# A change to a kernel

A Trainium2 kernel in raw Bass. Each change is traced through the code before it is run; then its result is given, and at the end why.

## The inputs

From the reference program:

~~~python
D_MODEL = 1024
BATCH = 1
SEQ = 512
DEPTH = 2
D_FF = 4 * D_MODEL
EPS = 1e-6
NEG_BIG = -1e30
M_HEADS = 4
M_DIM = D_MODEL // 16
M_WIDTH = M_HEADS * M_DIM
M_CONV = 4
M_CHUNK = 128
A_HEADS = 4
A_DIM = D_MODEL // 16
A_WIDTH = A_HEADS * 2 * A_DIM
ROT_DIM = A_DIM // 4
ROPE_THETA = 500000.0
Q_BLOCK = 128
H_HEADS = 4
H_DK = D_MODEL // 16
H_DV = D_MODEL // 16
H_WIDTH = H_HEADS * H_DV
H_CHUNK = 64
D_MIX = M_WIDTH + A_WIDTH + H_WIDTH
M_COLS = 4 * M_WIDTH + 2 * M_HEADS
A_COLS = 3 * A_WIDTH
H_COLS = 4 * H_WIDTH
D_IN = M_COLS + A_COLS + H_COLS
N_A_LAYERS = DEPTH // 2
N_B_LAYERS = DEPTH - N_A_LAYERS
D_FF_2 = ((8 * D_MODEL // 3 + 255) // 256) * 256
N_FFN_PER_LAYER = 2
POOL_WINDOWS = (2, 4, 8, 16)
POOL_GROUPS = len(POOL_WINDOWS)
POOL_GROUP_DIM = D_MODEL // POOL_GROUPS
ATTN_GROUPS = ((128, 1), (512, 4), (2048, 16))
N_ATTN_GROUPS = len(ATTN_GROUPS)
HEAD_DIM = 64
HEADS_PER_GROUP = D_MODEL // (2 * HEAD_DIM)
O_WIDTH = HEADS_PER_GROUP * HEAD_DIM
def setup_inputs(seed=0):
    out = dict(first_inputs(seed))
    for name, value in second_inputs(seed + 1).items():
        if name != "x":
            out[name + "_2"] = value
    return out
def setup_inputs(seed=0):
    import zlib
    import numpy as np
    out = dict(_drawn_inputs(seed))
    spreads = {}
    factors = {'mlstm_norm_g': 22.603,
     'diff_q_norm_g': 4.649,
     'diff_k_norm_g': 4.394,
     'diff_subln_g': 4.06,
     'hgrn_lb_param': 2.904,
     'hgrn_norm_g': 24.03,
     'kv_norm_gain_2': 61.357,
     'norm2_g': 2.84,
     'pool_scale_2': 23.56,
     'norm_gain_2': 4.376}
    for name, (base, spread) in spreads.items():
        noise = np.random.default_rng([zlib.crc32(name.encode()), seed]).standard_normal(out[name].shape)
        drawn = base * np.exp(spread * noise) if base else spread * noise
        out[name] = __import__('jax').numpy.asarray(drawn.astype(out[name].dtype))
    for name, factor in factors.items():
        out[name] = (out[name] * factor).astype(out[name].dtype)
    return out
~~~

## The kernel

This version passes the check below. Parts that the changes do not touch are left out, as marked.

~~~python
import math
from collections import namedtuple
import numpy as np
import concourse.bass as bass
from concourse import mybir
F32 = mybir.dt.float32
F32R = mybir.dt.float32r
BF16 = mybir.dt.bfloat16
U8 = mybir.dt.uint8
I32 = mybir.dt.int32
ALU = mybir.AluOpType
ACT = mybir.ActivationFunctionType
AX = mybir.AxisListType
P = 128
D = 1024
T = 512
DEPTH = 2
KC = D // P
HD = 64
# ... lines 20 to 29 left out
SLOT = 2048
# ... lines 31 to 88 left out
TILE = T * 4
# ... lines 90 to 92 left out
XL_AT = XH_AT + KC * TILE
BIG_AT = XL_AT + KC * TILE
# ... lines 95 to 98 left out
    out, first = {}, 0
    def add(name, count, nk, tiles, evac, norm=False):
# ... lines 101 to 128 left out
PHASES = phases()
UNITS = [ph for ph in PHASES.values() for _ in range(ph.count)]
NARROW = ("gates", "in_n", "in_ah", "out", "q", "o")
def first_banks():
    at, before, last, base = [], [], {}, 4
    for u, ph in enumerate(UNITS):
        narrow = ph.name.rstrip("01") in NARROW
        base = (base + 2) % (4 if narrow else 6)
        at.append(base)
        before.append(last.get(base))
# ... lines 139 to 146 stand in the diff
    def __init__(self, nc, name, values):
        self.handle, self.n, self.name, self.values = nc.alloc_semaphore(name), 0, name, values
    def tick(self, *event, by=1):
        self.n += by
        if event:
            self.values[(self.name, event)] = self.n
        return self.handle
    def __getitem__(self, event):
        return self.values.get((self.name, event if isinstance(event, tuple) else (event,)))
# ... lines 156 to 163 left out
    def wait_ge(self, signal, value):
        if self.counting:
            return
        if self.through.get(signal.name, 0) < value:
            self.through[signal.name] = value
            self.e.wait_ge(signal.handle, value)
# ... lines 170 to 179 left out
    for i, _ in enumerate(steps):
# ... lines 181 to 186 left out
    for i, _ in enumerate(steps):
# ... lines 188 to 191 left out
    for i, _ in enumerate(steps):
# ... lines 193 to 195 left out
    for _ in steps:
# ... lines 197 to 207 left out
class Kernel:
    def __init__(self, nc, dram):
        self.nc, self.dram, self.values, self.signals = nc, dram, {}, []
        at = nc.alloc_sbuf_tensor_at
        self.raw = [at(f"raw{s}", [P, SLOT], F32, offset=RING_AT + s * SLOT * 4) for s in range(2)]
        self.whi = [at(f"whi{s}", [P, SLOT], F32R, offset=RING_AT + (2 + s) * SLOT * 4) for s in range(2)]
        self.wlo = [at(f"wlo{s}", [P, SLOT], F32R, offset=RING_AT + (4 + s) * SLOT * 4) for s in range(2)]
        self.x = at("x", [P, KC, T], F32, offset=X_AT)
        self.xh = at("xh", [P, KC, T], F32R, offset=XH_AT)
        self.xl = at("xl", [P, KC, T], F32R, offset=XL_AT)
        self.scr = at("scr", [P, 2 * KC, T], F32, offset=XH_AT)
        self.u = at("u", [P, U_TILES, T], F32, offset=BIG_AT)
        self.mh = at("mh", [P, KC, T], F32R, offset=BIG_AT + 28 * TILE)
        self.ml = at("ml", [P, KC, T], F32R, offset=BIG_AT + 36 * TILE)
        self.spare = at("spare", [P, 2 * KC, T], F32, offset=BIG_AT + 28 * TILE)
        self.ah = at("ah", [P, 16, T], F32R, offset=BIG_AT)
        self.al = at("al", [P, 16, T], F32R, offset=BIG_AT + 16 * TILE)
        self.al2 = at("al2", [P, 12, T], F32R, offset=BIG_AT + 12 * TILE)
        self.f_own = at("f", [P, KC, T], F32, offset=BIG_AT + 26 * TILE)
# ... lines 227 to 232 stand in the diff
        self.ones = self.keep("ones", [P, P], F32)
        self.cols = self.keep("cols", [P, N_ROWS], F32)
        self.rs = self.keep("rs", [P, T], F32)
        self.sqacc = self.keep("sqacc", [P, T], F32)
        self.ta = [self.keep(f"ta{i}", [P, T], F32) for i in range(2)]
# ... lines 238 to 240 left out
        self.freq = self.keep("freq", [P, 1], F32)
        self.gate_b = self.keep("gate_b", [4, 4], F32)
        self.lb = self.keep("lb", [P, 8], F32)
        self.tiny = self.keep("tiny", [P, 64], F32)
        assert self.small <= END, self.small - END
# ... lines 246 to 251 stand in the diff
        self.norm_pe, self.norm_v, self.norm_a = self.new_signal("norm_product"), self.new_signal("norm_vector"), self.new_signal("norm_root")
        self.start_pe, self.start_v = self.new_signal("start_turned"), self.new_signal("start_vector")
        self.counts, self.spilled = self.new_signal("counts_landed"), self.new_signal("spilled")
        self.reloaded = [self.new_signal(f"reloaded{j}") for j in range(6)]
        self.out_pe, self.out_a, self.stored = self.new_signal("out_turned"), self.new_signal("out_copied"), self.new_signal("stored")
        self.m_pe, self.m_v, self.m_a = self.new_signal("mlstm_product"), self.new_signal("mlstm_vector"), self.new_signal("mlstm_curve")
        self.h_pe, self.h_v, self.h_a = self.new_signal("hgrn_product"), self.new_signal("hgrn_vector"), self.new_signal("hgrn_curve")
        self.d_pe, self.d_v, self.d_a = self.new_signal("diff_product"), self.new_signal("diff_vector"), self.new_signal("diff_curve")
        self.d_landed = self.new_signal("diff_tables_landed")
        self.dh_pe, self.dh_v, self.dh_a = [[self.new_signal(f"heads{n}_{what}") for n in range(2)] for what in ("product", "vector", "curve")]
        self.b_pe, self.b_v, self.b_a = [[self.new_signal(f"dilated{n}_{what}") for n in range(2)] for what in ("product", "vector", "curve")]
        self.r_landed, self.r_v, self.r_a = self.new_signal("positions_landed"), self.new_signal("rotary_vector"), self.new_signal("rotary_curve")
        self.w_landed = self.new_signal("weight_rows_landed")
        self.w_pe, self.w_v, self.w_a = self.new_signal("weight_product"), self.new_signal("weight_vector"), self.new_signal("weight_curve")
    def new_signal(self, name):
        self.signals.append(Signal(self.nc, name, self.values))
        return self.signals[-1]
# ... lines 269 to 283 left out
    def operand(self, name, j, k):
        if name.startswith("down"):
            return self.ah[:, k, :], self.al[:, k, :]
        if name.startswith("back"):
            return self.ah[:, k, :], self.al2[:, k, :]
        if name.startswith("out") or name.startswith("gateupc"):
            return self.mh[:, k, :], self.ml[:, k, :]
        if name == "pool_group":
            return self.mh[:, 2 * j + k, :], self.ml[:, 2 * j + k, :]
        if name == "o":
            return self.oh[:, k, :], self.ol[:, k, :]
        return self.xh[:, k, :], self.xl[:, k, :]
# ... lines 296 to 314 left out
    def sources(self, ph, j):
# ... lines 316 to 326 left out
        if name.startswith("down"):
            return self.halves(d["w_down"][int(name[4])], ph.nk, P, int(name[5]) * F1_GROUPS[0] * P, j * P)
        if name.startswith("back"):
            l, i = divmod("abcd".index(name[4]), 2)
            return self.halves(d["ffn_w_down_2"][l, i], ph.nk, P, int(name[5]) * F2_GROUPS[0] * P, j * P)
        if name == "pool_group":
            return self.halves(d["pool_w_group_2"][0][j], 2, 2 * P, 0, 0)
        table = {"pool_in": d["pool_w_in_2"][0], "pool_out": d["pool_w_out_2"][0], "k": d["w_k_2"], "v": d["w_v_2"],
# ... lines 335 to 375 stand in the diff
                raw, hi, lo = [w[slot][:, 0:n].rearrange("p (k s n) -> p k s n", s=2, n=P)[:, :, t, :] for w in (self.raw, self.whi, self.wlo)]
                g.e.tensor_tensor(lo, raw, hi.bitcast(F32), ALU.subtract).then_inc(self.lo_made.tick(u, t), 1)
            self.lo_made.tick(u, by=0)
            return
        g.e.tensor_tensor(self.wlo[slot][:, 0:n], self.raw[slot][:, 0:n], self.whi[slot][:, 0:n].bitcast(F32),
                          ALU.subtract).then_inc(self.lo_made.tick(u), 1)
    def pe_operand(self, name, j, k):
        pe = self.pe
        if name.startswith("out"):
            l = int(name[3])
            if k < 2:
                pe.wait_ge(self.m_v, self.m_v["mixed", l, k])
            elif k < 6:
                n = (k - 2) % 2
                pe.wait_ge(self.dh_v[n], self.dh_v[n]["mixed", l, k - 2])
            else:
                pe.wait_ge(self.h_v, self.h_v["mixed", l, k - 6])
        elif name == "pool_group":
            pe.wait_ge(self.part_v, self.part_v[name, 2 * j + k])
        elif name == "o":
            pe.wait_ge(self.w_v, self.w_v["o", k])
        elif self.part_v[name, k]:
            pe.wait_ge(self.part_v, self.part_v[name, k])
# ... lines 399 to 407 stand in the diff
            if name.startswith("out") and j < 2:
                l = int(name[3])
                pe.wait_ge(self.h_v, self.h_v["mixed", l, 1])
                if j == 1:
# ... lines 412 to 418 stand in the diff
                    cut = slice(k * HD, k * HD + HD)
                    pe.e.matmul(bank[0:HD, :], hi[:, cut], self.xh[:, k, :], start=k == 0, stop=False)
                    pe.e.matmul(bank[0:HD, :], hi[:, cut], self.xl[:, k, :], start=False, stop=False)
                    last = pe.e.matmul(bank[0:HD, :], lo[:, cut], self.xh[:, k, :], start=False, stop=k == KC - 1)
                last.then_inc(self.tile_done.tick(u), 1)
                yield
                self.unit = u + 1
# ... lines 426 to 428 left out
            w, count = ph.tiles * P, 0
            for t, k in chunks:
# ... lines 431 to 434 left out
                if t:
                    pe.wait_ge(self.lo_made, self.lo_made[u])
                    if last_there is not None:
                        pe.wait_ge(self.tile_read, self.tile_read[last_there])
                xh, xl = self.operand(name, j, k)
# ... lines 440 to 442 left out
                if k == ks[-1]:
                    last.then_inc(self.tile_done.tick(u, t), 1)
                    if t == ph.tiles - 1:
                        self.tile_done.tick(u, by=0)
                count += 1
                if name.startswith("in_ah") and 1 <= j <= 4:
                    if count == 6:
                        self.pe_partner(int(name[5]), j - 1)
                    elif count == (11 if j < 4 else 10):
                        self.pe_head_sums(int(name[5]), j - 1)
                    elif count == 14 and j == 4:
# ... lines 454 to 460 stand in the diff
                self.pe_sum()
# ... lines 462 to 467 stand in the diff
        pe.wait_ge(self.norm_v, self.norm_v["rs", n - 1])
        for b in range(NB):
            self.mm(col[:, b:b + 1], self.sqacc[:, b * P:b * P + P], self.ones[:, 0:1], b == 0, False)
        pe.wait_ge(self.part_a, self.part_a["last square", n])
# ... lines 472 to 475 left out
    def pe_sum(self):
        pe, n, col = self.pe, self.norms, self.bank[6]
        if n in POOL_SUMS:
            pe.wait_ge(self.part_g, self.part_g["sum", n])
        else:
            pe.wait_ge(self.part_v, self.part_v["sum", n])
        if n:
            pe.wait_ge(self.norm_v, self.norm_v["rs", n - 1])
        for b in range(NB):
            last = self.mm(col[:, b:b + 1], self.sqacc[:, b * P:b * P + P], self.ones[:, 0:1], b == 0, b == NB - 1)
        last.then_inc(self.norm_pe.tick("sum", n), 1)
# ... lines 487 to 493 left out
    def dve_norm(self):
        v, n = self.v, self.norms
        self.dve_factors()
        v.e.tensor_copy(self.rs[:], self.bank[7][:]).then_inc(self.norm_v.tick("rs", n), 1)
# ... lines 498 to 510 left out
            v.wait_ge(self.norm_pe, self.norm_pe["sum", self.norms - 1])
        v.e.memset(self.sqacc[:], 0.0).then_inc(self.part_v.tick(), 1)
        self.cleared = self.part_v.n
    def dve_dense(self, name):
        ph = PHASES[name]
# ... lines 516 to 524 stand in the diff
                    elif step == (13 if j < 4 else 12):
                        self.dve_head_sums(int(name[5]), j - 1)
                    elif step == 15 and j == 4:
                        self.dve_head_means(int(name[5]))
                elif name.startswith("in_ah") and j == 5:
                    if step == 2:
                        self.dve_head_inverses(int(name[5]))
# ... lines 532 to 538 stand in the diff
                self.unit = u + 1
                continue
            for t in range(tiles):
                self.v.wait_ge(self.tile_done, self.tile_done[(u, t) if ph.tiles else u])
                read = self.tile_read.tick(u, t)
                self.dve_tile(ph, j, t, self.bank[FIRST_BANK[u] + t], read)
            self.tile_read.tick(u, by=0)
            self.unit = u + 1
    def dve_tile(self, ph, j, t, bank, read):
        v, name, evac, u = self.v, ph.name, ph.evac, ph.first + j
# ... lines 549 to 553 left out
        elif evac in ("scaled", "keys", "values", "queries", "pooled"):
# ... lines 555 to 558 left out
        elif evac in ("residual", "residual_last"):
            x = self.x[:, jj, :]
            v.e.tensor_tensor(x, bank[:], x, ALU.add).then_inc(read, 1)
            if evac == "residual_last":
                self.dve_square(key, jj)
                v.wait_ge(self.part_a, self.part_a["hi", u, t])
                v.e.scalar_tensor_tensor(self.xl[:, jj, :], x, self.gain(SPLIT_GAIN[name], jj), self.xh[:, jj, :].bitcast(F32),
                                         ALU.mult, ALU.subtract).then_inc(self.part_v.tick(CONSUMER[name], jj), 1)
        elif evac == "relu":
            self.dve_rs()
            v.e.scalar_tensor_tensor(self.ta[t][:], bank[:], 0.0, self.rs[:], ALU.max, ALU.mult).then_inc(read, 1)
            v.wait_ge(self.part_a, self.part_a["hi", u, t])
            v.e.tensor_tensor(self.al[:, jj, :], self.tb[t][:], self.ah[:, jj, :].bitcast(F32),
                              ALU.subtract).then_inc(self.part_v.tick(CONSUMER[name], jj), 1)
        elif evac == "swiglu":
# ... lines 574 to 578 left out
            if t == 1:
                v.wait_ge(self.tile_read, self.tile_read[u, 1])
# ... lines 581 to 583 left out
                v.wait_ge(self.part_a, self.part_a["hi", u])
                v.e.tensor_tensor(self.al2[:, j, :], r[:], self.ah[:, j, :].bitcast(F32),
                                  ALU.subtract).then_inc(self.part_v.tick(CONSUMER[name], j), 1)
        elif evac == "grouped":
            if j:
                v.wait_ge(self.part_a, self.part_a["hi", u - 1, t])
                v.wait_ge(self.part_v, self.part_v[CONSUMER[name], jj - 2])
            v.e.tensor_scalar(self.ta[t][:], bank[:], self.gain(R_POOL, jj), None, ALU.mult).then_inc(read, 1)
            v.wait_ge(self.part_a, self.part_a["hi", u, t])
            v.wait_ge(self.tile_read, self.tile_read[u, t])
            v.e.tensor_tensor(self.xl[:, jj, :], self.ta[t][:], self.xh[:, jj, :].bitcast(F32),
                              ALU.subtract).then_inc(self.part_v.tick(CONSUMER[name], jj), 1)
        else:
            dst = self.f(name)[:, jj, :]
            if evac.startswith("f_add"):
                v.e.tensor_tensor(dst, bank[:], dst, ALU.add).then_inc(read, 1)
            else:
                v.e.tensor_copy(dst, bank[:]).then_inc(read, 1)
# ... lines 602 to 613 left out
    def dve_pooled(self, ph, j, t):
        v, u = self.v, ph.first + j
        src, s = self.u[:, 2 * j + t, :], [self.u[:, 8 + 2 * t, :], self.u[:, 9 + 2 * t, :]]
        own = src
        v.wait_ge(self.tile_read, self.tile_read[u, t])
        if j:
            v.wait_ge(self.part_a, self.part_a["hi", u - 1, t])
            v.wait_ge(self.part_v, self.part_v["pool_group", 2 * j - 2 + t])
        w, n = 1, 0
        while w < POOL_WINDOWS[j]:
            dst = s[n % 2]
            v.e.tensor_copy(dst[:, 0:w], src[:, 0:w])
            v.e.tensor_tensor(dst[:, w:T], src[:, w:T], src[:, 0:T - w], ALU.add).then_inc(self.part_v.tick(), 1)
            v.wait_ge(self.part_v, self.part_v.n)
            src = dst
            w *= 2
            n += 1
        dst = s[n % 2]
        v.wait_ge(self.counts, self.counts["all"])
        v.e.tensor_tensor(dst, src, self.u[:, 14 + j, :], ALU.mult).then_inc(self.part_v.tick(), 1)
        v.wait_ge(self.part_v, self.part_v.n)
        v.e.tensor_tensor(dst, dst, own, ALU.subtract).then_inc(self.part_v.tick("window", u, t), 1)
        v.wait_ge(self.part_v, self.part_v.n)
        v.wait_ge(self.part_a, self.part_a["hi", u, t])
        v.e.tensor_tensor(self.ml[:, 2 * j + t, :], dst, self.mh[:, 2 * j + t, :].bitcast(F32),
                          ALU.subtract).then_inc(self.part_v.tick("pool_group", 2 * j + t), 1)
    def act_norm(self):
        a, n = self.a, self.norms
        a.wait_ge(self.norm_v, self.norm_v["mean", n])
        a.e.activation(self.tiny[:, 4:8], self.tiny[:, 0:4], ACT.Sqrt).then_inc(self.norm_a.tick("root", n), 1)
        self.norms += 1
    def act_dense(self, name):
# ... lines 646 to 657 stand in the diff
                self.act_tile(ph, j, t)
            self.unit = u + 1
    def act_tile(self, ph, j, t):
        a, name, evac, u = self.a, ph.name, ph.evac, ph.first + j
        jj = j * ph.tiles + t
        if name.startswith("in_ah") and j < 4:
# ... lines 664 to 667 left out
            a.e.activation(self.turn_parts()[3][t], self.bank[FIRST_BANK[u] + t][:], ACT.Square).then_inc(self.d_a.tick("square", l, j, t), 1)
        elif evac == "residual_last":
            x = self.x[:, jj, :]
            a.wait_ge(self.tile_read, self.tile_read[u, t])
            self.act_square(x, u, t, jj)
            a.e.activation(self.xh[:, jj, :], x, ACT.Copy, scale=self.gain(SPLIT_GAIN[name], jj)).then_inc(self.part_a.tick("hi", u, t), 1)
        elif evac in ("f_last", "f_add_last"):
            a.wait_ge(self.tile_read, self.tile_read[u, t])
# ... lines 676 to 678 left out
        elif evac == "relu":
            if j:
                a.wait_ge(self.part_v, self.part_v[CONSUMER[name], jj - 2])
            a.wait_ge(self.tile_read, self.tile_read[u, t])
            a.e.activation(self.tb[t][:], self.ta[t][:], ACT.Square).then_inc(self.part_a.tick("square", u, t), 1)
            a.wait_ge(self.part_a, self.part_a["square", u, t])
            a.e.activation(self.ah[:, jj, :], self.tb[t][:], ACT.Copy).then_inc(self.part_a.tick("hi", u, t), 1)
        elif evac == "swiglu":
            if t == 0:
                a.wait_ge(self.tile_read, self.tile_read[u, 0])
# ... lines 689 to 691 left out
            else:
                a.wait_ge(self.part_v, self.part_v["gated", u])
                a.e.activation(self.ah[:, j, :], self.ta[1][:], ACT.Copy).then_inc(self.part_a.tick("hi", u), 1)
        elif evac == "pooled":
            n = len(bin(POOL_WINDOWS[j])) - 3
            a.wait_ge(self.part_v, self.part_v["window", u, t])
            a.e.activation(self.mh[:, 2 * j + t, :], self.u[:, 8 + 2 * t + n % 2, :], ACT.Copy).then_inc(self.part_a.tick("hi", u, t), 1)
        elif evac == "grouped":
            a.wait_ge(self.tile_read, self.tile_read[u, t])
            a.e.activation(self.xh[:, jj, :], self.ta[t][:], ACT.Copy).then_inc(self.part_a.tick("hi", u, t), 1)
        elif evac in ("keys", "values") and t == 0 and u > PHASES["k"].first:
            self.act_spill(2 * (u - 1 - PHASES["k"].first))
        elif evac == "queries" and t == 0:
            for tile in (2 * j, 12 + 2 * j):
                a.e.dma_start(self.qkv[:, 12 + tile:14 + tile, :],
                              self.dram["kv"][tile:tile + 2].rearrange("j p t -> p j t")).then_inc(self.reloaded[j].tick("all", by=16), 16)
    def act_square(self, src, u, t, jj):
        a = self.a
        if jj:
            a.wait_ge(self.part_v, self.part_v[("added", u, t - 1) if t else ("added", u - 1, UNITS[u - 1].tiles - 1)])
        a.e.activation(self.tb[1][:], src, ACT.Square).then_inc(self.part_a.tick("square", u, t), 1)
    def act_spill(self, tile):
        a = self.a
        a.wait_ge(self.tile_read, self.tile_read[PHASES["k"].first + tile // 2])
        a.e.dma_start(self.dram["kv"][tile:tile + 2].rearrange("j p t -> p j t"),
                      self.qkv[:, tile:tile + 2, :]).then_inc(self.spilled.tick("all", by=16), 16)
# ... lines 718 to 743 left out
    def dve_low(self, n, j, gain, consumer):
        v = self.v
        v.wait_ge(self.part_v, self.part_v["x", n, j])
        v.wait_ge(self.part_a, self.part_a["x hi", n, j])
        v.e.scalar_tensor_tensor(self.xl[:, j, :], self.x[:, j, :], self.gain(gain, j), self.xh[:, j, :].bitcast(F32),
                                 ALU.mult, ALU.subtract).then_inc(self.part_v.tick(consumer, j), 1)
    def act_post_norm(self, gain, next_gain):
        a, n = self.a, self.norms
        self.act_norm()
        for j in range(KC):
# ... lines 754 to 757 left out
            a.e.activation(self.xh[:, j, :], x, ACT.Copy, scale=self.gain(next_gain, j)).then_inc(self.part_a.tick("x hi", n, j), 1)
# ... lines 759 to 764 left out
    def sp_start(self):
        sp, d = self.sp, self.dram
        rows = self.u[:, 26, 0:2 * P].rearrange("p (a n) -> p a n", a=2)
        def load(dst, src):
            sp.e.dma_start(dst, src).then_inc(self.parameters.tick("all", by=16), 16)
# ... lines 770 to 775 left out
        for at, src in ((R_NORM1, long(d["norm1_g"])), (R_NORM2, long(d["norm2_g"])),
                        (R_GAIN2, d["norm_gain_2"].rearrange("l g (c p) -> (l g c) p", p=P))):
            load(rows[at:at + src.shape[0], 0, :], src)
        for at, src in ((R_KV, d["kv_norm_gain_2"].rearrange("(c p) -> c p", p=P)), (R_POOL, long(d["pool_scale_2"])),
                        (R_CONV, d["mlstm_conv_w"].rearrange("l k (c p) -> (l k c) p", p=P)),
                        (R_LB, long(d["hgrn_lb_param"])), (R_SUB, d["diff_subln_g"])):
            load(rows[at - P:at - P + src.shape[0], 1, :], src)
        for at, name in ((R_MN, "mlstm_norm_g"), (R_QN, "diff_q_norm_g"), (R_KN, "diff_k_norm_g"), (R_HN, "hgrn_norm_g")):
# ... lines 784 to 789 left out
    def pe_start(self):
        pe, bank = self.pe, self.bank[5]
        rows, n = self.u[:, 26, 0:2 * P].rearrange("p (a n) -> p a n", a=2), N_ROWS - P
        pe.wait_ge(self.parameters, self.parameters["all"])
# ... lines 794 to 805 left out
    def dve_start(self):
# ... lines 807 to 810 left out
        v.wait_ge(self.parameters, self.parameters["all"])
# ... lines 812 to 829 left out
    def dve_start_low(self, j):
        v = self.v
        v.wait_ge(self.part_a, self.part_a["start hi", j])
        v.wait_ge(self.start_v, self.start_v["x", j])
        v.e.scalar_tensor_tensor(self.xl[:, j, :], self.x[:, j, :], self.gain(R_NORM1, j), self.xh[:, j, :].bitcast(F32),
                                 ALU.mult, ALU.subtract).then_inc(self.part_v.tick("in_m0", j), 1)
    def act_start(self):
        a = self.a
        a.e.dma_start(self.xt(), self.dram["x"][0].rearrange("(b p) d -> p b d", p=P)).then_inc(self.x_landed.tick("x", by=16), 16)
        self.act_hi(0)
        for j in range(KC):
            a.wait_ge(self.start_v, self.start_v["x", j])
            x = self.x[:, j, :]
            a.e.activation(self.xh[:, j, :], x, ACT.Copy, scale=self.gain(R_NORM1, j)).then_inc(self.part_a.tick("start hi", j), 1)
# ... lines 844 to 871 left out
    def sp_store(self):
        sp = self.sp
# ... lines 874 to 881 left out
        for first in range(0, len(tiles), n):
# ... lines 883 to 902 left out
        for first in range(0, len(tiles), n):
# ... lines 904 to 927 left out
        for first in range(0, len(tiles), n):
# ... lines 929 to 947 left out
    def mlstm_parts(self):
        sp = lambda k: self.spare[:, k, :]
# ... lines 950 to 953 left out
    def pe_mlstm(self, l):
        pe, done, v, a = self.pe, self.m_pe, self.m_v, self.m_a
        s_bank, row_bank, *sum_banks = [self.bank[b] for b in (4, 5, 6, 7)]
        sp, weights, enb, den, rows = self.mlstm_parts()
# ... lines 958 to 960 left out
        for _ in range(4):
# ... lines 962 to 967 left out
        for _ in range(4):
# ... lines 969 to 980 left out
        def scores(h, b):
            i, part = h // 2, slice(h % 2 * HD, h % 2 * HD + HD)
# ... lines 983 to 991 left out
        for i in range(2):
# ... lines 993 to 1000 left out
            for e in range(2):
# ... lines 1002 to 1007 left out
                for b in range(NB):
# ... lines 1009 to 1017 left out
                    for j in range(b + 1):
                        src = wt[:, j, b * P:b * P + P]
# ... lines 1020 to 1037 left out
    def dve_mlstm(self, l):
        v, done, pe, a = self.v, self.m_v, self.m_pe, self.m_a
        s_bank, row_bank, *sum_banks = [self.bank[b] for b in (4, 5, 6, 7)]
        sp, weights, enb, den, rows = self.mlstm_parts()
# ... lines 1042 to 1094 left out
        for i in range(2):
# ... lines 1096 to 1118 left out
            for e in range(2):
                part = slice(e * HD, e * HD + HD)
# ... lines 1121 to 1129 left out
    def act_mlstm(self, l):
        a, done, pe, v = self.a, self.m_a, self.m_pe, self.m_v
        s_bank, row_bank, *sum_banks = [self.bank[b] for b in (4, 5, 6, 7)]
        sp, weights, enb, den, rows = self.mlstm_parts()
# ... lines 1134 to 1163 left out
        for i in range(2):
# ... lines 1165 to 1168 left out
            for e in range(2):
                part = slice(e * HD, e * HD + HD)
# ... lines 1171 to 1187 left out
            for e in range(2):
                part, other = slice(e * HD, e * HD + HD), slice(HD - e * HD, P - e * HD)
# ... lines 1190 to 1219 left out
    def act_tables(self, l):
        a, done, v, t = self.a, self.d_a, self.d_v, self.tiny
        cos, sin, part, square, vectors, products = self.turn_parts()
        first = PHASES[f"in_m{l}"].first
# ... lines 1224 to 1236 left out
    def dve_tables(self, l):
        v, done, a, t = self.v, self.d_v, self.d_a, self.tiny
        cos, sin, part, square, vectors, products = self.turn_parts()
        first = PHASES[f"in_m{l}"].first
# ... lines 1241 to 1259 left out
    def dve_turn(self, l, j):
        v, done, u = self.v, self.d_v, PHASES[f"in_ah{l}"].first + j
        cos, sin, part, square, vectors, products = self.turn_parts()
# ... lines 1263 to 1269 left out
    def pe_partner(self, l, j):
        pe, u = self.pe, PHASES[f"in_ah{l}"].first + j
        part = self.turn_parts()[2]
# ... lines 1273 to 1292 left out
        bank, rows = self.bank[FIRST_BANK[u]], self.diff_parts()[1][0:16, :]
# ... lines 1294 to 1344 left out
        self.tile_read.tick(u, by=0)
        v.e.tensor_copy(rows[0:16, :], ps[0:16, :]).then_inc(read, 1)
    def pe_heads(self, l, n, banks):
        pe, done, v, a = self.pe, self.dh_pe[n], self.dh_v[n], self.dh_a[n]
        bufs, rows = self.diff_parts()
        at, p0, p1 = bufs[3 * n:3 * n + 3]
# ... lines 1351 to 1356 left out
        for h in (n, n + 2):
# ... lines 1358 to 1369 left out
            for qb in range(NB):
# ... lines 1371 to 1374 left out
                for e, bank in enumerate(s_banks):
                    part = slice(e * HD, e * HD + HD)
# ... lines 1377 to 1413 left out
        at, p0, p1 = bufs[3 * n:3 * n + 3]
# ... lines 1415 to 1474 left out
        at, p0, p1 = bufs[3 * n:3 * n + 3]
# ... lines 1476 to 1516 left out
    def dve_lower_bounds(self):
        v, done, t, lb = self.v, self.h_v, self.tiny, self.lb
        p = [self.cols[:, R_LB + 2 * l:R_LB + 2 * l + 2] for l in range(DEPTH)]
        def step(instruction):
# ... lines 1521 to 1540 left out
    def pe_hgrn(self, l, banks):
        pe, done, v, a = self.pe, self.h_pe, self.h_v, self.h_a
        b, dd, z, at, kt, qs, ks, st, keep, rows, out = self.hgrn_parts()
        x_bank, y_bank = both = [self.bank[k] for k in banks]
        pe.wait_ge(self.tile_read, self.tile_read[PHASES[f"in_ah{l}"].first + 9])
        for i in range(2):
# ... lines 1547 to 1558 left out
            for c in range(NB):
                for e in range(2):
                    part, blk = slice(e * HD, e * HD + HD), slice(c * P, c * P + P)
# ... lines 1562 to 1567 left out
            for n in range(len(LEVELS)):
# ... lines 1569 to 1571 left out
                for c in range(NB):
                    for e in range(2):
                        part, blk = slice(e * HD, e * HD + HD), slice(c * P, c * P + P)
# ... lines 1575 to 1597 left out
            for c in range(1, NB):
                blk, before = slice(c * P, c * P + P), slice((c - 1) * P, c * P)
# ... lines 1600 to 1615 left out
        b, dd, z, at, kt, qs, ks, st, keep, rows, out = self.hgrn_parts()
# ... lines 1617 to 1709 left out
        b, dd, z, at, kt, qs, ks, st, keep, rows, out = self.hgrn_parts()
# ... lines 1711 to 1772 left out
        a, last = self.a, PHASES["backc1"].first - 1
# ... lines 1774 to 1778 left out
        for dst, name in ((sin, "sin"), (cos, "cos")):
            a.wait_ge(self.r_v, self.r_v[name])
            a.e.activation(dst, dst, ACT.Sin).then_inc(self.r_a.tick("tables"), 1)
    def dve_rotary(self):
        v, done = self.v, self.r_v
        cos, sin, t, ang, pos = self.rotary_parts()
        def step(instruction, *event):
# ... lines 1786 to 1794 left out
        for dst, name, turn, shift in ((sin, "sin", 0.0, 0.0), (cos, "cos", 0.25, math.pi / 2)):
            step(v.e.tensor_scalar(t, ang, 1 / TWO_PI, turn, ALU.mult, ALU.add))
            step(v.e.tensor_scalar(t, t, whole, whole, ALU.add, ALU.subtract))
            src = ang
            for c in (c1, c2, TWO_PI - c1 - c2):
                step(v.e.scalar_tensor_tensor(dst, t, -c, src, ALU.mult, ALU.add))
                src = dst
# ... lines 1802 to 1818 left out
    def pe_dilated(self, n):
# ... lines 1820 to 1822 left out
        first = PHASES["q"].first
# ... lines 1824 to 1826 left out
        while self.items:
# ... lines 1828 to 1852 left out
            pair = self.reloaded[2 * g + i // 2]
# ... lines 1854 to 1861 left out
            def out(r):
# ... lines 1863 to 1866 left out
                for m, (qb, kb, mask) in enumerate(rounds[r][0]):
                    for e in range(2):
                        part = slice(e * HD, e * HD + HD)
# ... lines 1870 to 1872 left out
            for r, (pairs, spans) in enumerate(rounds):
# ... lines 1874 to 1876 left out
                for m, (qb, kb, mask) in enumerate(pairs):
                    for e in range(2):
                        part = slice(e * HD, e * HD + HD)
# ... lines 1880 to 1904 left out
        first = PHASES["q"].first
# ... lines 1906 to 1955 left out
        first = PHASES["q"].first
# ... lines 1957 to 1997 left out
        first = PHASES["q"].first
        self.items, self.stream_of = [(i, g) for g in range(3) for i in range(4)], {}
        self.unit = first
# ... lines 2001 to 2030 left out
    def dve_weights(self):
# ... lines 2032 to 2043 left out
        v.e.tensor_tensor(w, top.unsqueeze(2).to_broadcast([P, NB, 3, 8]), tops, ALU.subtract).then_inc(done.tick("below"), 1)
# ... lines 2045 to 2054 left out
        v.e.tensor_tensor(rows[32:56].rearrange("p (j r) -> p r j", r=4), self.bank[6][0:24, :].rearrange("p (r j) -> p r j", r=4),
                          rows[0:24].bitcast(F32).rearrange("p (j r) -> p r j", r=4), ALU.subtract).then_inc(done.tick("rest"), 1)
        for i in range(4):
# ... lines 2058 to 2072 left out
            v.e.tensor_tensor(self.ol[:, i, :], acc[:], self.oh[:, i, :].bitcast(F32), ALU.subtract).then_inc(done.tick("o", i), 1)
    def act_weights(self):
# ... lines 2075 to 2080 left out
        a.e.activation(self.xl[0:24, 3, :].rearrange("p (j r) -> p r j", r=4), self.bank[6][0:24, :].rearrange("p (r j) -> p r j", r=4),
                       ACT.Copy).then_inc(done.tick("rows"), 1)
        for i in range(4):
            a.wait_ge(v, v["sum", i])
            a.e.activation(self.oh[:, i, :], self.tb[i % 2][:], ACT.Copy).then_inc(done.tick("o", i), 1)
    def dve_operand_c(self):
        v = self.v
        for j in range(KC):
            v.wait_ge(self.part_a, self.part_a["c hi", j])
            v.e.scalar_tensor_tensor(self.ml[:, j, :], self.x[:, j, :], self.gain(R_GAIN2 + 6 * KC, j), self.mh[:, j, :].bitcast(F32),
                                     ALU.mult, ALU.subtract).then_inc(self.part_v.tick("gateupc0", j), 1)
    def act_operand_c(self):
        a = self.a
        a.wait_ge(self.part_v, self.part_v["x", self.norms - 2, KC - 1])
        for j in range(KC):
            a.e.activation(self.mh[:, j, :], self.x[:, j, :], ACT.Copy,
                           scale=self.gain(R_GAIN2 + 6 * KC, j)).then_inc(self.part_a.tick("c hi", j), 1)
    def mixers(self, l, rest, mlstm, heads, hgrn, out):
        first = PHASES[f"in_ah{l}"].first
# ... lines 2100 to 2155 left out
    def vector(self):
# ... lines 2157 to 2181 left out
        self.v.wait_ge(self.spilled, self.spilled["all"])
# ... lines 2183 to 2195 left out
    def scalar(self):
# ... lines 2197 to 2214 left out
        for g in range(4):
            a.e.dma_start(self.u[:, 14 + g, :], self.dram["inv_count"][g:g + 1, :].to_broadcast([P, T])).then_inc(self.counts.tick("all", by=16), 16)
# ... lines 2217 to 2226 left out
        a.wait_ge(self.spilled, self.spilled["all"])
# ... lines 2228 to 2236 left out
        for name in ("gateupd0", "backd0", "gateupd1", "backd1"):
            run(self.act_dense(name))
        self.act_post_norm(gain(1, 5), None)
        self.act_store()
    def gpsimd(self):
        self.pool_lo(0)
        self.pool_start()
# ... lines 2244 to 2253 stand in the diff
        nc = self.nc
        for counting in (True, False):
            for s in self.signals:
                s.n = 0
            engines = [Blank()] * 5 if counting else [nc.tensor, nc.vector, nc.scalar, nc.gpsimd, nc.sync]
            self.pe, self.v, self.a, self.g, self.sp = [Queue(e, counting) for e in engines]
            for program in (self.tensor, self.vector, self.scalar, self.gpsimd, self.sync):
                self.unit = self.norms = self.cleared = 0
# ... lines 2262 to 2269 left out
def kernel(**inputs):
# ... lines 2271 to 2275 left out
    dram = {name: nc.dram_tensor(f"in_{name}", a.shape, mybir.dt.from_np(a.dtype), kind="ExternalInput").ap()
            for name, a in arrays.items()}
    dram["kv"] = nc.dram_tensor("kv", (24, P, T), F32).ap()
    dram["out"] = nc.dram_tensor("out", (1, T, D), F32, kind="ExternalOutput").ap()
# ... lines 2280 to 2282 left out
~~~

## The check

Each version is built for the chip and then run in the instruction-level simulator with its race detector on. The run must end, and the outputs must be finite and agree with the reference within bounds. A version can fail by a data race, a semaphore race, a deadlock, NaN or inf, wrong values, a read of memory that it has not written, or a refusal by the build. The simulator fills memory that was never written with NaN and refuses most reads of bytes that still belong to an earlier tile.

## Change 1, to the kernel above

~~~diff
--- before.py
+++ after.py
@@ -139,8 +139,22 @@
         last[base] = u
     return at, before
 FIRST_BANK, BANKS_BEFORE = first_banks()
+TOGETHER = {"gateupb0": {1: (34, 38)}, "k": {1: (34, 38)}, "gateupd0": {0: (12, 16), 1: (20, 0)}}
+OUTSIDE = {PHASES[name].first + j: at for name, units in TOGETHER.items() for j, at in units.items()}
 def in_halves(u):
-    return u < len(UNITS) and UNITS[u].name in ("pool_in", "gateupb0", "k", "q", "gateupd0") and u == UNITS[u].first + 1
+    return u < len(UNITS) and UNITS[u].name in ("pool_in", "q") and u == UNITS[u].first + 1
+def behind_squares(u):
+    ph = UNITS[u]
+    return ph.name in TOGETHER and 2 <= u - ph.first < 2 + len(TOGETHER[ph.name])
+def ring_slots():
+    slot, before, last, n = {}, {}, {}, 0
+    for u in range(len(UNITS)):
+        if u not in OUTSIDE:
+            slot[u], before[u] = n % 2, last.get(n % 2)
+            last[n % 2] = u
+            n += 1
+    return slot, before
+RING_SLOT, SLOT_BEFORE = ring_slots()
 def words(ph):
     return ph.nk * (ph.tiles * P if ph.tiles else HD)
 class Signal:
@@ -227,6 +241,11 @@
         self.qkv = at("qkv", [P, 36, T], F32, offset=BIG_AT)
         self.oh = at("oh", [P, 4, T], F32R, offset=BIG_AT + 36 * TILE)
         self.ol = at("ol", [P, 4, T], F32R, offset=BIG_AT + 40 * TILE)
+        self.aside = {}
+        for u, places in OUTSIDE.items():
+            raw_at, hi_at = places
+            self.aside[u] = [at(f"aside{u}_{part}", [P, SLOT], dtype, offset=BIG_AT + k * TILE)
+                             for part, dtype, k in (("raw", F32, raw_at), ("hi", F32R, hi_at), ("lo", F32R, raw_at))]
         self.small = SMALL_AT
         self.const = self.keep("const", [P, N_KEPT, P], F32)
         self.sel = self.keep("sel", [16, 8, P], F32)
@@ -246,6 +265,7 @@
         self.bank = [nc.alloc_psum_tensor(f"bank{i}", [P, T], F32) for i in range(8)]
         self.x_landed, self.parameters = self.new_signal("x_landed"), self.new_signal("parameters_landed")
         self.raw_landed = [self.new_signal("raw_landed0"), self.new_signal("raw_landed1")]
+        self.aside_landed, self.aside_hi, self.aside_lo = [self.new_signal(f"aside_{what}") for what in ("landed", "hi", "lo")]
         self.hi_made, self.lo_made = self.new_signal("hi_made"), self.new_signal("lo_made")
         self.tile_done, self.tile_read = self.new_signal("tile_done"), self.new_signal("tile_read")
         self.part_v, self.part_a, self.part_g = self.new_signal("operand_made"), self.new_signal("curve_made"), self.new_signal("squares_summed")
@@ -335,41 +355,77 @@
                  "q": d["attn_w_q_2"][0], "o": d["attn_w_o_2"][0]}
         return self.halves(table[name], ph.nk, 2 * P, 0, j * 2 * P)
     def sp_load(self, u):
-        sp, ph, slot = self.sp, UNITS[u], u % 2
-        j, raw = u - ph.first, self.raw[u % 2]
-        if u >= 2:
-            sp.wait_ge(self.lo_made, self.lo_made[u - 2])
+        if u in OUTSIDE:
+            return
+        sp, ph, slot = self.sp, UNITS[u], RING_SLOT[u]
+        j, raw = u - ph.first, self.raw[slot]
+        if SLOT_BEFORE[u] is not None:
+            sp.wait_ge(self.lo_made, self.lo_made[SLOT_BEFORE[u]])
         if ph.tiles == 0:
             l = int(ph.name[5])
             for s in range(2):
                 src = self.dram["w_in"][l][:, GATES + 4 * s:GATES + 4 * s + 4].rearrange("(k p) n -> p k n", p=P)
                 dst = raw[:, 0:KC * HD].rearrange("p (k n) -> p k n", n=HD)[:, :, 32 * s:32 * s + 4]
                 sp.e.dma_start(dst, src).then_inc(self.raw_landed[slot].tick(u, by=16), 16)
-        elif ph.evac == "swiglu":
+        else:
+            self.sp_unit(u, raw, self.raw_landed[slot])
+    def sp_unit(self, u, raw, landed):
+        sp, ph, j = self.sp, UNITS[u], u - UNITS[u].first
+        if ph.evac == "swiglu":
             l, i = divmod("abcd".index(ph.name[6]), 2)
             col = (int(ph.name[7]) * F2_GROUPS[0] + j) * P
             for s, w in enumerate(("ffn_w_gate_2", "ffn_w_up_2")):
                 src = self.dram[w][l, i].rearrange("(k p) n -> p k n", p=P)[:, :, col:col + P]
                 dst = raw[:].rearrange("p (k s n) -> p k s n", s=2, n=P)[:, :, s, :]
-                sp.e.dma_start(dst, src).then_inc(self.raw_landed[slot].tick(u, by=16), 16)
+                sp.e.dma_start(dst, src).then_inc(landed.tick(u, by=16), 16)
         else:
             for at, h, w, src in self.sources(ph, j):
                 dst = raw[:, at:at + h * w].rearrange("p (k n) -> p k n", n=w)
-                sp.e.dma_start(dst, src).then_inc(self.raw_landed[slot].tick(u, by=16), 16)
+                sp.e.dma_start(dst, src).then_inc(landed.tick(u, by=16), 16)
+    def sp_aside(self, name):
+        sp, first = self.sp, PHASES[name].first
+        if name == "gateupb0":
+            sp.wait_ge(self.tile_done, self.tile_done[PHASES["pool_group"].first + 3])
+        elif name == "k":
+            sp.wait_ge(self.tile_done, self.tile_done[PHASES["gateupb0"].first + 1])
+        else:
+            for n in range(2):
+                sp.wait_ge(self.b_v[n], self.b_v[n]["all out"])
+        for j in TOGETHER[name]:
+            self.sp_unit(first + j, self.aside[first + j][0], self.aside_landed)
+    def act_aside(self, u):
+        a, (raw, hi, lo), n = self.a, self.aside[u], words(UNITS[u])
+        a.wait_ge(self.aside_landed, self.aside_landed[u])
+        if UNITS[u].name == "gateupd0":
+            a.wait_ge(self.w_v, self.w_v["o", 3])
+        a.e.activation(hi[:, 0:n], raw[:, 0:n], ACT.Copy).then_inc(self.aside_hi.tick(u), 1)
+    def pool_aside(self, u):
+        g, (raw, hi, lo), n = self.g, self.aside[u], words(UNITS[u])
+        g.wait_ge(self.aside_hi, self.aside_hi[u])
+        g.e.tensor_tensor(lo[:, 0:n], raw[:, 0:n], hi[:, 0:n].bitcast(F32), ALU.subtract).then_inc(self.aside_lo.tick(u), 1)
+    def split(self, u):
+        return self.aside[u][1:] if u in OUTSIDE else (self.whi[RING_SLOT[u]], self.wlo[RING_SLOT[u]])
+    def pe_weights_made(self, u):
+        if u in OUTSIDE:
+            self.pe.wait_ge(self.aside_lo, self.aside_lo[u])
+        else:
+            self.pe.wait_ge(self.lo_made, self.lo_made[(u, 0) if in_halves(u) else u])
     def act_hi(self, u):
-        if u >= len(UNITS) or u <= self.rounded:
+        if u >= len(UNITS) or u <= self.rounded or u in OUTSIDE:
             return
         self.rounded = u
-        a, slot, n = self.a, u % 2, words(UNITS[u])
+        a, slot, n = self.a, RING_SLOT[u], words(UNITS[u])
         a.wait_ge(self.raw_landed[slot], self.raw_landed[slot][u])
-        if u >= 2:
-            a.wait_ge(self.tile_done, self.tile_done[u - 2])
+        if SLOT_BEFORE[u] is not None:
+            a.wait_ge(self.tile_done, self.tile_done[SLOT_BEFORE[u]])
         a.e.activation(self.whi[slot][:, 0:n], self.raw[slot][:, 0:n], ACT.Copy).then_inc(self.hi_made.tick(u), 1)
     def pool_lo(self, u):
-        if u >= len(UNITS):
+        if u >= len(UNITS) or u in OUTSIDE:
             return
-        g, slot, n = self.g, u % 2, words(UNITS[u])
+        g, slot, n = self.g, RING_SLOT[u], words(UNITS[u])
         g.wait_ge(self.hi_made, self.hi_made[u])
+        if behind_squares(u):
+            g.wait_ge(self.part_v, self.part_v["squares of", UNITS[u].name])
         if in_halves(u):
             g.wait_ge(self.part_v, self.part_v["squares of", UNITS[u].name])
             for t in range(2):
@@ -399,9 +455,11 @@
     def pe_dense(self, name):
         ph, pe = PHASES[name], self.pe
         ks = ORDER.get(name, tuple(range(ph.nk)))
-        for j in range(ph.count):
-            u, slot = ph.first + j, (ph.first + j) % 2
-            pe.wait_ge(self.lo_made, self.lo_made[(u, 0) if in_halves(u) else u])
+        if name in TOGETHER:
+            yield from self.pe_two_units(ph)
+        for j in range(2 if name in TOGETHER else 0, ph.count):
+            u = ph.first + j
+            self.pe_weights_made(u)
             last_there = BANKS_BEFORE[u]
             if last_there is not None:
                 pe.wait_ge(self.tile_read, self.tile_read[(last_there, 0) if UNITS[last_there].tiles == 2 else last_there])
@@ -412,7 +470,7 @@
                     pe.wait_ge(self.dh_v[0], self.dh_v[0]["mixed", l, 2])
             if name == "o" and j < 2:
                 pe.wait_ge(self.w_v, self.w_v["o", 3])
-            hi, lo = self.whi[slot], self.wlo[slot]
+            hi, lo = self.split(u)
             if ph.tiles == 0:
                 bank = self.bank[FIRST_BANK[u]]
                 for k in range(KC):
@@ -454,7 +512,7 @@
                         self.pe_head_columns(int(name[5]))
                 elif name.startswith("in_ah") and j == 5 and count == 5:
                     self.pe_head_rows(int(name[5]))
-                if ph.norm and name != "q" and j == 1 and count == 4:
+                if ph.norm and name != "q" and j == (2 if name in TOGETHER else 1) and count == 4:
                     self.pe_spread()
                 yield
             if j == 0 and ph.norm:
@@ -462,6 +520,28 @@
                 if name == "q":
                     self.pe_spread()
             self.unit = u + 1
+    def pe_two_units(self, ph):
+        pe, w = self.pe, 2 * P
+        for u in (ph.first, ph.first + 1):
+            self.pe_weights_made(u)
+            pe.wait_ge(self.tile_read, self.tile_read[BANKS_BEFORE[u]])
+        for k in range(ph.nk):
+            self.pe_operand(ph.name, 0, k)
+            for u in (ph.first, ph.first + 1):
+                hi, lo = self.split(u)
+                xh, xl = self.operand(ph.name, u - ph.first, k)
+                for t in range(2):
+                    at, bank = k * w + t * P, self.bank[FIRST_BANK[u] + t][:]
+                    pe.e.matmul(bank, hi[:, at:at + P], xh, start=k == 0, stop=False)
+                    pe.e.matmul(bank, hi[:, at:at + P], xl, start=False, stop=False)
+                    last = pe.e.matmul(bank, lo[:, at:at + P], xh, start=False, stop=k == ph.nk - 1)
+                    if k == ph.nk - 1:
+                        last.then_inc(self.tile_done.tick(u, t), 1)
+                        if t:
+                            self.tile_done.tick(u, by=0)
+                    yield
+        self.pe_sum()
+        self.unit = ph.first + 2
     def pe_post_norm(self):
         pe, n, col = self.pe, self.norms, self.bank[6]
         pe.wait_ge(self.part_v, self.part_v["most", n])
@@ -516,9 +596,15 @@
         tiles = max(1, ph.tiles)
         if ph.evac in ("residual_last", "f_last", "f_add_last"):
             self.dve_clear()
+        if name in TOGETHER:
+            for _ in range(4 * ph.nk):
+                yield
+            self.dve_norm()
         for j in range(ph.count):
             u = ph.first + j
             for step in range(ph.nk * ph.tiles if ph.tiles else 1):
+                if name in TOGETHER and j < 2:
+                    break
                 if name.startswith("in_ah") and 1 <= j <= 4:
                     if step == 8:
                         self.dve_partner(int(name[5]), j - 1)
@@ -532,7 +618,7 @@
                     elif step == 7:
                         self.dve_head_rows(int(name[5]))
                 yield
-            if j == 0 and ph.norm:
+            if j == 0 and ph.norm and name not in TOGETHER:
                 self.dve_norm()
             if name.startswith("in_ah") and j < 4:
                 self.dve_turn(int(name[5]), j)
@@ -646,12 +732,23 @@
         ph = PHASES[name]
         for j in range(ph.count):
             u = ph.first + j
-            self.act_hi(u + 1)
-            for step in range(ph.nk * ph.tiles if ph.tiles else 1):
+            pair = name in TOGETHER and j < 2
+            self.act_hi(u + 2 if pair else u + 1)
+            if (name, j) in (("pool_out", 2), ("backb1", 3)):
+                self.act_aside(PHASES["gateupb0" if name == "pool_out" else "k"].first + 1)
+            elif (name, j) == ("o", 0):
+                for n in range(2):
+                    self.act_aside(PHASES["gateupd0"].first + n)
+            for step in range((0 if j else 4 * ph.nk) if pair else ph.nk * ph.tiles if ph.tiles else 1):
                 if name.startswith("in_ah") and j == 5 and step == 1:
                     self.act_head_roots(int(name[5]))
                 yield
-            if j == 0 and ph.norm:
+            if pair:
+                if j == 0:
+                    self.act_norm()
+                    if u in OUTSIDE:
+                        self.act_hi(u + 3)
+            elif j == 0 and ph.norm:
                 self.act_norm()
                 self.act_hi(u + 2)
             for t in range(ph.tiles):
@@ -2244,10 +2341,17 @@
         for ph in PHASES.values():
             for j in range(ph.count):
                 self.pool_lo(ph.first + j + 1)
+                if (ph.name, j) in (("pool_out", 2), ("backb1", 3)):
+                    self.pool_aside(PHASES["gateupb0" if ph.name == "pool_out" else "k"].first + 1)
+                elif ph.name == "o" and j < 2:
+                    self.pool_aside(PHASES["gateupd0"].first + j)
     def sync(self):
         self.sp_load(0)
         self.sp_start()
         for u in range(1, len(UNITS)):
+            for name, phase, j in (("gateupb0", "pool_out", 2), ("k", "backb1", 3), ("gateupd0", "o", 2)):
+                if u == PHASES[phase].first + j:
+                    self.sp_aside(name)
             self.sp_load(u)
         self.sp_store()
     def build(self):
~~~

### Trace

1. Inventory, in diff order.
- Tables: `TOGETHER` and `OUTSIDE` take gateupb0 unit 1, k unit 1 and gateupd0 units 0 and 1 out of the ring. `RING_SLOT` and `SLOT_BEFORE` replace `u % 2` and `u - 2`. `in_halves` shrinks to pool_in and q. `behind_squares` is new.
- `self.aside`: raw, hi and lo views of 2048 fp32 (8192 bytes, four tiles) inside BIG, with lo on top of raw.
- Signals: `aside_landed`, `aside_hi`, `aside_lo`, one each.
- `sp_load` uses the ring tables. `sp_unit`, `sp_aside`, `act_aside`, `pool_aside`, `split` and `pe_weights_made` are new. `act_hi` and `pool_lo` skip outside units.
- `pe_dense` starts at j = 2 for these phases. `pe_two_units` handles units 0 and 1 on four banks, and the spread moves to j = 2.
- `dve_dense` and `act_dense` yield 4*nk times and then do the norm. `act_dense`, `gpsimd` and `sync` gain the aside calls.

2. Ring tables. With gateupb0's first unit F, slot s goes to F, the other to F+2, and s again to F+3. `SLOT_BEFORE[F+2]` is F-1 and `SLOT_BEFORE[F+3]` is F. ACT at F calls `act_hi(u + 2)`, which waits for tile_done[F-1], a finished unit. After the norm it calls `act_hi(u + 3)`, which waits for tile_done[F], and PE gives that without the new weights. For gateupd0, F and F+1 are both outside, so F+2 and F+3 follow F-2 and F-1. For gateupb0, `self.rounded` climbs F, F+2, F+3, and repeated calls return. Every ring unit is rounded once.

3. Could Pool block? At `("pool_out", 2)` it does `pool_lo` of unit 3, then `pool_aside(F+1)`. ACT does act_hi of unit 3 and then the aside in the same order. At o, ACT makes hi for o+1, then both asides, then o+2 at j = 1. Pool does lo(o+1), aside 0, lo(o+2), aside 1. All these come in an order ACT can supply. SP's aside waits are on pool_group's last tile_done, gateupb0's second unit, and the dilated outputs. None needs a load that SP still holds back behind them. No cycle shows in the printed lines.

4. Space for gateupb0 unit 1: raw/lo on tiles 34 to 37, hi on 38 to 41. These overlap mh[6:8] and ml[0:6]. Their reader is pool_group, and SP waits for `tile_done[PHASES["pool_group"].first + 3]`. PE completes matmuls in program order, so the earlier units are covered. The f region ends at tile 33, ah at 15, al2 at 23. This placement is clear.

5. k unit 1 uses the same tiles. SP waits for gateupb0 unit 1's tile_done, a matmul increment, and that unit's last tile follows all reads of the aside weights. Later writers are `act_operand_c` and `dve_operand_c` into mh and ml. Are they behind PE's reads? `self.norms - 2` places that call after k's norm. In k's ACT program, `act_spill` at j = 2 waits tile_read of k unit 1. The exact call line is left out, but the printed ones are consistent. The reloads into qkv up to tile 35 come in q, later still. The rotary placement is left out.

6. gateupd0 unit 0: raw/lo 12 to 15, hi 16 to 19. Unit 1: raw/lo 20 to 23, hi 0 to 3. ah[:, 0] is tile 0 and al2[:, 0] is tile 12. Could swiglu evacuation of unit 0 overwrite weights while PE reads unit 1? The ah write waits for `"gated"`, and gating needs rs. rs needs `pe_sum` and `pe_spread`, both issued behind every matmul of the two units. In-order completion on PE puts those reads first. The hi writes wait for `self.w_v["o", 3]`. Which qkv tiles the weighting step reads is not printed.

7. PSUM. Wide phases step by 2 modulo 6, so F, F+1 and F+2 use three distinct pairs. F+2's banks were last used by F-1. After o, whose bases stay in 0 and 2, the pairs still rotate distinctly: from 2 they are 4, 0, 2, and from 0 they are 2, 4, 0. `pe_two_units` waits tile_read of the previous dense unit on each pair before writing. Each accumulation has its own bank, with start at k = 0 and stop at nk-1, so no group clears another's bits. The spread at j = 2 comes behind F+2's banks and lo, and DVE's norm does not stand before either. `behind_squares` waits on part_v, produced before the norm.

8. Operands. lo = raw - hi is written exactly over raw, same element order and size, on GpSimd in SBUF. The hi view is bitcast to F32 for reading as in the ring. ACT reads fp32 and writes F32R in SBUF. All are permitted places.

9. Landing counts. `sp_aside` runs:
`for j in TOGETHER[name]: self.sp_unit(first + j, self.aside[first + j][0], self.aside_landed)`.
For gateupb0 there is one swiglu unit: two DMAs, 32 increments, wait 32. That is the full count. For k there is one unit; call the total after it N. ACT had consumed the earlier landing before, and SP's k wait on tile_done follows it, so nothing older is in flight.

10. gateupd0 has both units. Unit 0 issues gate and up, `landed.tick(u, by=16)` twice, so `aside_landed[F]` = N+32. Unit 1 issues two more at once, with no wait between, giving `aside_landed[F+1]` = N+64. Four DMAs are in flight on one semaphore. `act_aside(F)` then emits `a.wait_ge(self.aside_landed, self.aside_landed[u])`, that is >= N+32. Can that be met without unit 0 having landed? Each DMA posts up to 16 separate increments, one per SDMA engine. The Trainium skill's DMA page says completion is not FIFO per issuing engine, and that DMAs sharing a semaphore in flight can fill each other's count. For instance 28 from unit 0 and 4 from unit 1 make N+32.

11. Does another line force unit 0's landing first? The next wait in `act_aside`, `w_v["o", 3]`, concerns the weighting work, not these loads. SP has no wait on the landing. The only full-count wait, N+64, belongs to `act_aside(F+1)` and comes after the activation that reads `raw` at tiles 12 to 15. The ring avoids this with two `raw_landed` signals and the lo_made wait before reuse. Other shared DMA signals (`parameters`, `counts`, `spilled`) are waited on at their "all" total, and `reloaded` has one signal per j. The suspicion stands.

12. Weighing. Structure, banks and buffer reuse hold on the printed lines. The fault is the intermediate wait N+32 on `aside_landed` with unit 1's DMAs already issued: increments of different DMAs can satisfy it. The consequent early read of raw is a data race too, but its root and first form is the semaphore wait. The forecast is a semaphore race at the first gateupd0 aside.

Verdict before the run: it fails with a semaphore race (chance of passing: 17 in 100).

### Result

The version failed with a semaphore race.

~~~text
SemaphoreRace: Activation (I-22813) waits for semaphore $104 aside_landed >= 96, which can be met by SP (I-24484) (incremented it to 80), SP (I-24485) (incremented it to 96) and also by SP (I-24486) (incremented it to 112), SP (I-24487) (incremented it to 128): on hardware the wait may pass after either.
~~~

## Trying a fix

Step 10 found this fault: N is 64, so Activation's `aside_landed >= 96` wants SP's I-24484 and I-24485 of gateupd0 unit 0, while unit 1's I-24486 and I-24487 (to 112, 128) can fill it. Each in-flight unit needs its own signal, indexed by j.

~~~diff
--- before.py
+++ after.py
@@ -266,5 +266,6 @@
         self.x_landed, self.parameters = self.new_signal("x_landed"), self.new_signal("parameters_landed")
         self.raw_landed = [self.new_signal("raw_landed0"), self.new_signal("raw_landed1")]
-        self.aside_landed, self.aside_hi, self.aside_lo = [self.new_signal(f"aside_{what}") for what in ("landed", "hi", "lo")]
+        self.aside_landed = [self.new_signal(f"aside_landed{j}") for j in range(2)]
+        self.aside_hi, self.aside_lo = [self.new_signal(f"aside_{what}") for what in ("hi", "lo")]
         self.hi_made, self.lo_made = self.new_signal("hi_made"), self.new_signal("lo_made")
         self.tile_done, self.tile_read = self.new_signal("tile_done"), self.new_signal("tile_read")
@@ -393,8 +394,9 @@
                 sp.wait_ge(self.b_v[n], self.b_v[n]["all out"])
         for j in TOGETHER[name]:
-            self.sp_unit(first + j, self.aside[first + j][0], self.aside_landed)
+            self.sp_unit(first + j, self.aside[first + j][0], self.aside_landed[j])
     def act_aside(self, u):
         a, (raw, hi, lo), n = self.a, self.aside[u], words(UNITS[u])
-        a.wait_ge(self.aside_landed, self.aside_landed[u])
+        landed = self.aside_landed[u - UNITS[u].first]
+        a.wait_ge(landed, landed[u])
         if UNITS[u].name == "gateupd0":
             a.wait_ge(self.w_v, self.w_v["o", 3])
~~~

Unit 0 of gateupd0 alone uses `aside_landed0`, so its wait for 32 takes both of its DMAs. On `aside_landed1` the units of gateupb0, k and gateupd0 follow one another, each issued behind the earlier unit's use. One more semaphore is allocated. The remaining risk is a hidden data race over tiles 0 to 23 with the weighting work, or over the tiles of k's unit, since those layouts are partly left out. Chance of passing: 80 in 100.

The patched version passed the check.

The pass confirms that one landing signal per unit in flight removes the race; the patched version was not run on a chip. The patch cures the fault: the wait for unit 0 now counts only that unit's two DMAs. It adds no wait between the loads, so both units of gateupd0 still load together. It costs one more semaphore. No other printed place needs mending, as `aside_hi` and `aside_lo` are ticked by one compute engine each.

## Why change 1 failed

The deciding rule is the Trainium skill's DMA page: the engines of a DMA finish independently, each posting its own increment, so DMAs in flight on one semaphore can fill each other's count. Before the change these units went through the ring, with two `raw_landed` signals and a `lo_made` wait before reuse. A chip is exposed too: ACT may round raw bytes that have not landed, giving wrong gate or up weights (chip effect not run).

The trace in hindsight. Steps 9 to 11 decided it, and they hold.

Step 2 is false in one place. For gateupb0 it says "After the norm it calls `act_hi(u + 3)`", but that call stands under `if u in OUTSIDE`, and unit F of gateupb0 is not in it. There F+3 is rounded by `act_hi(u + 2)` at j = 1. Of the three phases, gateupd0 alone makes the call at F, where it waits for tile_done[F-1].

Step 5 left the rotary placement and the `act_operand_c` call line open, step 6 the tiles that the weighting reads, and step 7 took the "squares of" producer on trust. The patched version keeps those lines and passes, which settles them for the simulator only. Step 12's data race is the same fault seen from the bytes, and the patched version does not have it.

To carry over. When a change puts several units' DMAs in flight on one semaphore, check whether any wait leaves uncounted an increment that is ordered neither after that wait nor after the increments that it counts. Among such DMAs an intermediate count identifies no particular one, even when one engine issued them all in order.
